# Early PSUM evacuation of the deferred input projections, per-granule weight splitting with a post-statistics hold, and scratch-tag sharing around the layer norm

A Trainium2 kernel in Tile, reviewed for correctness before it was run.

## The reference

~~~python
import math
import jax
import jax.numpy as jnp
from jax import lax
import numpy as np
D_MODEL = 2048
BATCH = 1
SEQ = 256
DEPTH = 4
N_MIXERS = 3
N_META = 16
GRID_W = 64
NA_WIN_ROWS = 8
NA_WIN_COLS = 16
Q_BLOCK = 128
A_HEADS = 16
A_HEAD_DIM = D_MODEL // A_HEADS
A_WIDTH = A_HEADS * A_HEAD_DIM
B_HEADS = 8
B_HEAD_DIM = D_MODEL // (2 * B_HEADS)
B_WIDTH = 2 * B_HEADS * B_HEAD_DIM
C_HEADS = 16
C_KV_HEADS = 4
C_HEAD_DIM = D_MODEL // C_HEADS
C_WIDTH = C_HEADS * C_HEAD_DIM
C_WINDOW = 128
N_A = (DEPTH + 2) // 3
N_B = (DEPTH + 1) // 3
N_C = DEPTH // 3
DEEPNORM_ALPHA = (2 * DEPTH) ** 0.25
DEEPNORM_BETA = (8 * DEPTH) ** -0.25
LN_EPS = 1e-5
RMS_EPS = 1e-5
NEG_INF = -1e30
kernel_name = 'hybrid_na_diff_swa_deepnorm_encoder'
F32 = jnp.float32
def _layer_norm(x, g, b):
    xf = x.astype(F32)
    mu = jnp.mean(xf, -1, keepdims=True)
    var = jnp.mean(jnp.square(xf - mu), -1, keepdims=True)
    y = (xf - mu) * lax.rsqrt(var + LN_EPS) * g.astype(F32) + b.astype(F32)
    return y.astype(x.dtype)
def _alibi_slopes(n_heads):
    return jnp.exp2(-8.0 * jnp.arange(1, n_heads + 1, dtype=F32) / n_heads)
def _na_branch(h, w_in, rpb):
    Bn, L, _ = h.shape
    S = L - N_META
    rows = S // GRID_W
    wr = min(NA_WIN_ROWS, rows)
    H, dh = A_HEADS, A_HEAD_DIM
    proj = jnp.einsum('bld,de->ble', h, w_in)
    q, k, v, z = jnp.split(proj, 4, axis=-1)
    q = q.reshape(Bn, L, H, dh) * (dh ** -0.5)
    k = k.reshape(Bn, L, H, dh)
    v = v.reshape(Bn, L, H, dh)
    qm, km, vm = q[:, :N_META], k[:, :N_META], v[:, :N_META]
    s_mm = jnp.einsum('bqhd,bkhd->bhqk', qm, km).astype(F32)
    p_mm = jax.nn.softmax(s_mm, -1).astype(v.dtype)
    o_meta = jnp.einsum('bhqk,bkhd->bqhd', p_mm, vm)
    qg = q[:, N_META:].reshape(Bn, rows, GRID_W, H, dh)
    kg = k[:, N_META:].reshape(Bn, rows, GRID_W, H, dh)
    vg = v[:, N_META:].reshape(Bn, rows, GRID_W, H, dh)
    row_start = jnp.clip(jnp.arange(rows) - wr // 2, 0, rows - wr)
    col_pos = jnp.arange(GRID_W)
    col_start = jnp.clip(col_pos - NA_WIN_COLS // 2, 0, GRID_W - NA_WIN_COLS)
    col_idx = col_start[:, None] + jnp.arange(NA_WIN_COLS)[None]
    rpb_c = rpb[:, :, col_idx - col_pos[:, None] + NA_WIN_COLS - 1]
    def row_block(r):
        r0 = row_start[r]
        k_rows = lax.dynamic_slice_in_dim(kg, r0, wr, axis=1)
        v_rows = lax.dynamic_slice_in_dim(vg, r0, wr, axis=1)
        k_win = k_rows[:, :, col_idx]
        v_win = v_rows[:, :, col_idx]
        q_row = lax.dynamic_index_in_dim(qg, r, axis=1, keepdims=False)
        dr = r0 + jnp.arange(wr) - r
        bias = jnp.transpose(rpb_c[:, dr + NA_WIN_ROWS - 1], (0, 2, 1, 3))
        s_win = jnp.einsum('bqhd,biqjhd->bhqij', q_row, k_win).astype(F32) + bias[None].astype(F32)
        s_meta = jnp.einsum('bqhd,bkhd->bhqk', q_row, km).astype(F32)
        logits = jnp.concatenate([s_meta, s_win.reshape(Bn, H, GRID_W, wr * NA_WIN_COLS)], -1)
        p = jax.nn.softmax(logits, -1).astype(v.dtype)
        p_meta = p[..., :N_META]
        p_win = p[..., N_META:].reshape(Bn, H, GRID_W, wr, NA_WIN_COLS)
        return (jnp.einsum('bhqk,bkhd->bqhd', p_meta, vm)
                + jnp.einsum('bhqij,biqjhd->bqhd', p_win, v_win))
    o_grid = lax.map(row_block, jnp.arange(rows))
    o_grid = jnp.moveaxis(o_grid, 0, 1).reshape(Bn, S, H, dh)
    o = jnp.concatenate([o_meta, o_grid], 1).reshape(Bn, L, A_WIDTH)
    return o * jax.nn.silu(z)
def _diff_branch(h, w_in, lq1, lk1, lq2, lk2, subln_g, layer_idx):
    Bn, L, _ = h.shape
    S = L - N_META
    H, dh = B_HEADS, B_HEAD_DIM
    lambda_init = 0.8 - 0.6 * math.exp(-0.3 * layer_idx)
    proj = jnp.einsum('bld,de->ble', h, w_in)
    q, k, v, z = jnp.split(proj, 4, axis=-1)
    q = q.reshape(Bn, L, H, 2, dh) * (dh ** -0.5)
    k = k.reshape(Bn, L, H, 2, dh)
    v = v.reshape(Bn, L, H, 2 * dh)
    lam = (jnp.exp(jnp.sum(lq1.astype(F32) * lk1.astype(F32)))
           - jnp.exp(jnp.sum(lq2.astype(F32) * lk2.astype(F32))) + lambda_init)
    slopes = _alibi_slopes(H)
    key_pos = jnp.arange(S)
    def attend(q_blk, bias):
        s = jnp.einsum('bqhjd,bkhjd->bhjqk', q_blk, k).astype(F32) + bias[None, :, None]
        p = jax.nn.softmax(s, -1)
        a = p[:, :, 0] - lam * p[:, :, 1]
        return jnp.einsum('bhqk,bkhe->bqhe', a.astype(v.dtype), v)
    o_meta = attend(q[:, :N_META], jnp.zeros((H, N_META, L), F32))
    n_blk = S // Q_BLOCK
    q_real = q[:, N_META:].reshape(Bn, n_blk, Q_BLOCK, H, 2, dh)
    def block(n):
        q_blk = lax.dynamic_index_in_dim(q_real, n, axis=1, keepdims=False)
        q_pos = n * Q_BLOCK + jnp.arange(Q_BLOCK)
        dist = jnp.abs(q_pos[:, None] - key_pos[None]).astype(F32)
        bias = jnp.concatenate([jnp.zeros((H, Q_BLOCK, N_META), F32),
                                -slopes[:, None, None] * dist[None]], -1)
        return attend(q_blk, bias)
    o_real = lax.map(block, jnp.arange(n_blk))
    o_real = jnp.moveaxis(o_real, 0, 1).reshape(Bn, S, H, 2 * dh)
    o = jnp.concatenate([o_meta, o_real], 1).astype(F32)
    o = o * lax.rsqrt(jnp.mean(jnp.square(o), -1, keepdims=True) + RMS_EPS) * subln_g.astype(F32) * (1.0 - lambda_init)
    o = o.astype(h.dtype).reshape(Bn, L, B_WIDTH)
    return o * jax.nn.silu(z)
def _swa_branch(h, w_in, sink):
    Bn, L, _ = h.shape
    S = L - N_META
    Hk, dh = C_KV_HEADS, C_HEAD_DIM
    G = C_HEADS // C_KV_HEADS
    proj = jnp.einsum('bld,de->ble', h, w_in)
    q, k, v, z = jnp.split(proj, [C_WIDTH, C_WIDTH + Hk * dh, C_WIDTH + 2 * Hk * dh], axis=-1)
    q = q.reshape(Bn, L, Hk, G, dh) * (dh ** -0.5)
    k = k.reshape(Bn, L, Hk, dh)
    v = v.reshape(Bn, L, Hk, dh)
    km, vm = k[:, :N_META], v[:, :N_META]
    sink_l = sink.astype(F32).reshape(Hk, G)
    slopes = _alibi_slopes(C_HEADS).reshape(Hk, G)
    def attend(q_blk, k_blk, v_blk, bias):
        s = jnp.einsum('bqkgd,bskd->bkgqs', q_blk, k_blk).astype(F32) + bias[None]
        sk = jnp.broadcast_to(sink_l[None, :, :, None, None], s.shape[:-1] + (1,))
        p = jax.nn.softmax(jnp.concatenate([s, sk], -1), -1)[..., :-1]
        return jnp.einsum('bkgqs,bskd->bqkgd', p.astype(v_blk.dtype), v_blk)
    o_meta = attend(q[:, :N_META], km, vm, jnp.zeros((Hk, G, N_META, N_META), F32))
    n_blk = S // Q_BLOCK
    span = Q_BLOCK + 2 * C_WINDOW
    pad = ((0, 0), (C_WINDOW, C_WINDOW), (0, 0), (0, 0))
    k_pad = jnp.pad(k[:, N_META:], pad)
    v_pad = jnp.pad(v[:, N_META:], pad)
    q_real = q[:, N_META:].reshape(Bn, n_blk, Q_BLOCK, Hk, G, dh)
    def block(n):
        q0 = n * Q_BLOCK
        q_blk = lax.dynamic_index_in_dim(q_real, n, axis=1, keepdims=False)
        k_win = lax.dynamic_slice_in_dim(k_pad, q0, span, axis=1)
        v_win = lax.dynamic_slice_in_dim(v_pad, q0, span, axis=1)
        q_pos = q0 + jnp.arange(Q_BLOCK)
        k_pos = q0 - C_WINDOW + jnp.arange(span)
        dist = jnp.abs(q_pos[:, None] - k_pos[None])
        valid = (dist <= C_WINDOW) & (k_pos[None] >= 0) & (k_pos[None] < S)
        win_bias = jnp.where(valid[None, None],
                             -slopes[:, :, None, None] * dist.astype(F32)[None, None], NEG_INF)
        bias = jnp.concatenate([jnp.zeros((Hk, G, Q_BLOCK, N_META), F32), win_bias], -1)
        k_blk = jnp.concatenate([km, k_win], 1)
        v_blk = jnp.concatenate([vm, v_win], 1)
        return attend(q_blk, k_blk, v_blk, bias)
    o_real = lax.map(block, jnp.arange(n_blk))
    o_real = jnp.moveaxis(o_real, 0, 1).reshape(Bn, S, Hk, G, dh)
    o = jnp.concatenate([o_meta, o_real], 1).reshape(Bn, L, C_WIDTH)
    return o * jax.nn.silu(z)
def setup_inputs(seed: int = 0) -> dict:
    key = jax.random.key(seed)
    ks = jax.random.split(key, 16)
    nrm = jax.random.normal
    d_in = D_MODEL ** -0.5
    x = nrm(ks[0], (BATCH, SEQ, D_MODEL), F32)
    meta_tokens = nrm(ks[1], (N_META, D_MODEL), F32)
    w_in_a = nrm(ks[2], (N_A, D_MODEL, 4 * A_WIDTH), F32) * d_in
    rpb_a = nrm(ks[3], (N_A, A_HEADS, 2 * NA_WIN_ROWS - 1, 2 * NA_WIN_COLS - 1), F32) * 0.1
    w_in_b = nrm(ks[4], (N_B, D_MODEL, 4 * B_WIDTH), F32) * d_in
    lam_q1_b = nrm(ks[5], (N_B, B_HEAD_DIM), F32) * 0.1
    lam_k1_b = nrm(ks[6], (N_B, B_HEAD_DIM), F32) * 0.1
    lam_q2_b = nrm(ks[7], (N_B, B_HEAD_DIM), F32) * 0.1
    lam_k2_b = nrm(ks[8], (N_B, B_HEAD_DIM), F32) * 0.1
    subln_g_b = 1.0 + 0.02 * nrm(ks[9], (N_B, 2 * B_HEAD_DIM), F32)
    w_in_c = nrm(ks[10], (N_C, D_MODEL, 2 * C_WIDTH + 2 * C_KV_HEADS * C_HEAD_DIM), F32) * d_in
    sink_c = nrm(ks[11], (N_C, C_HEADS), F32)
    w_out = nrm(ks[12], (DEPTH, D_MODEL, D_MODEL), F32) * (D_MODEL ** -0.5) * DEEPNORM_BETA
    ln_g = 1.0 + 0.02 * nrm(ks[13], (DEPTH, D_MODEL), F32)
    ln_b = 0.02 * nrm(ks[14], (DEPTH, D_MODEL), F32)
    return {'x': x, 'meta_tokens': meta_tokens, 'w_in_a': w_in_a, 'rpb_a': rpb_a,
            'w_in_b': w_in_b, 'lam_q1_b': lam_q1_b, 'lam_k1_b': lam_k1_b,
            'lam_q2_b': lam_q2_b, 'lam_k2_b': lam_k2_b, 'subln_g_b': subln_g_b,
            'w_in_c': w_in_c, 'sink_c': sink_c, 'w_out': w_out, 'ln_g': ln_g, 'ln_b': ln_b}
def reference(x, meta_tokens, w_in_a, rpb_a, w_in_b, lam_q1_b, lam_k1_b, lam_q2_b,
              lam_k2_b, subln_g_b, w_in_c, sink_c, w_out, ln_g, ln_b):
    Bn = x.shape[0]
    meta = jnp.broadcast_to(meta_tokens.astype(x.dtype)[None], (Bn, N_META, D_MODEL))
    h = jnp.concatenate([meta, x], axis=1)
    for i in range(DEPTH):
        kind, j = i % N_MIXERS, i // N_MIXERS
        if kind == 0:
            y = _na_branch(h, w_in_a[j], rpb_a[j])
        elif kind == 1:
            y = _diff_branch(h, w_in_b[j], lam_q1_b[j], lam_k1_b[j], lam_q2_b[j],
                             lam_k2_b[j], subln_g_b[j], i)
        else:
            y = _swa_branch(h, w_in_c[j], sink_c[j])
        out = jnp.einsum('ble,ed->bld', y, w_out[i])
        h = _layer_norm(DEEPNORM_ALPHA * h + out, ln_g[i], ln_b[i])
    return h[:, N_META:]
_drawn_inputs = setup_inputs
def setup_inputs(seed=0):
    import zlib
    import numpy as np
    out = dict(_drawn_inputs(seed))
    spreads = {}
    factors = {'rpb_a': 8.0,
     'lam_q1_b': 6.143,
     'lam_k1_b': 3.459,
     'lam_q2_b': 4.277,
     'lam_k2_b': 8.0,
     'subln_g_b': 8.0,
     'sink_c': 8.0}
    for name, (base, spread) in spreads.items():
        noise = np.random.default_rng([zlib.crc32(name.encode()), seed]).standard_normal(out[name].shape)
        drawn = base * np.exp(spread * noise) if base else spread * noise
        out[name] = jnp.asarray(drawn.astype(out[name].dtype))
    for name, factor in factors.items():
        out[name] = (out[name] * factor).astype(out[name].dtype)
    return out
~~~

## The kernel before

This version passed the check below.

Parts that the change does not touch are left out, as marked.

~~~python
import math
from contextlib import ExitStack
import numpy as np
import concourse.bass as bass
import concourse.tile as tile
from concourse import mybir
from concourse._compat import with_exitstack
from concourse.masks import make_identity
F32 = mybir.dt.float32
F32R = mybir.dt.float32r
AF = mybir.ActivationFunctionType
ALU = mybir.AluOpType
AX = mybir.AxisListType
D = 2048
KT = D // 128
SEQ = 256
META = 16
NTOK = SEQ + META
GRID_W = 64
ROWS = SEQ // GRID_W
DEPTH = 4
KINDS = ("A", "B", "C", "A")
NBIAS = 368
ALPHA = (2 * DEPTH) ** 0.25
QSCALE = 128.0 ** -0.5
LAMBDA_INIT = 0.8 - 0.6 * math.exp(-0.3 * 1)
GRAN = 4
CHUNK = 4
LOOKAHEAD = 8
WARM = 8
DEFERRED = 7
TAIL = (8, 10, 11)
SETS = ("h", "y")
PAIR = 2
SCRATCH = 1024
BUFS = {"raw": 3, "wh": LOOKAHEAD // PAIR + 1, "wl": LOOKAHEAD // PAIR + 1, "qh": 2, "ql": 2, "kh": 2, "kl": 2,
        "vs": 2, "ez": 1, "gate": 3, "bias": 2, "s": 3, "nm": 4, "sm": 4, "nm2": 4, "sm2": 4,
        "ph": 1, "pl": 1, "pm": 1, "vm": 2, "ht": 3, "gb": 2, "vh": 2, "vl": 2,
        "os": 2, "sq": 2, "y": 1}
BANKS = {"acc": 3, "sc": 2, "tr": 2, "o": 1}
POS = np.array(
    [r * GRID_W + c for c in range(GRID_W // 2) for r in range(ROWS)]
    + [-1 - i for i in range(META)]
    + [r * GRID_W + c for c in range(GRID_W // 2, GRID_W) for r in range(ROWS)]
)
REAL = POS[POS >= 0]
def in_tiles(kind):
    t = []
    if kind == "A":
        for h in range(16):
            t += [(("q", h), h), (("k", h), 16 + h), (("v", h), 32 + h), (("z", h), 48 + h)]
    elif kind == "B":
        for h in range(8):
# ... lines 54 to 57 left out
    else:
        for g in range(4):
            h = 4 * g
            order = [("q", h), ("q", h + 1), ("z", h), ("q", h + 2), ("z", h + 1),
                     ("q", h + 3), ("z", h + 2), ("z", h + 3)]
            if g == 0:
                order = [("k", 0), ("v", 0), ("k", 1), ("v", 1)] + order
            elif g < 3:
                order[4:4] = [("k", g + 1), ("v", g + 1)]
            t += [((n, i), {"q": 0, "k": 16, "v": 20, "z": 24}[n] + i) for n, i in order]
    return t
def granules(layer):
    out = []
# ... lines 71 to 75 left out
    else:
        for key, e in t[:2]:
            out += [("in", e, k0, key) for k0 in range(0, KT - GRAN, GRAN)]
        out += [("in", e, KT - GRAN, key) for key, e in t[:2]]
        t = t[2:]
    for key, e in t:
        out += [("in", e, k0, key) for k0 in range(0, KT, GRAN)]
    for m in range(3):
        out += [("out", m, k0, ("o", m)) for k0 in range(0, KT - GRAN, GRAN)]
    out += [("out", m, KT - GRAN, ("o", m)) for m in range(3)]
    for m in range(3, KT):
        out += [("out", m, k0, ("o", m)) for k0 in range(0, KT, GRAN)]
    return out
def whole(t):
    return t.rearrange("p a b -> p (a b)")[:, :NTOK]
def grid(t):
    return t[:, :, 0:128]
def wide(t):
    return t.rearrange("p a b -> p (a b)")[:, :NTOK + 2]
def grid_wide(t):
    return t[:, :, 0:130]
class Emit:
    def __init__(self, ctx, tc, wts, xT, bias_a, dist_b, dist_c, lam_in, subln, sink, lnp, out):
        self.nc = nc = tc.nc
        self.tc = tc
        self.wts, self.bias_a, self.out = wts, bias_a, out
        self.sb = ctx.enter_context(tc.tile_pool(name="sb", bufs=1))
        self.ps = ctx.enter_context(tc.tile_pool(name="ps", bufs=1, space=bass.MemoryType.PSUM))
        self.n = 0
        self.tasks = []
        self.slot = 0
        self.ready = {}
        self.raw = []
        self.split = []
        self.seq = []
        self.inputs = (xT, dist_b, dist_c, lam_in, subln, sink, lnp)
    def st(self, shape, dt, tag):
        self.n += 1
        return self.sb.tile(shape, dt, tag=tag, name=f"{tag}_{self.n}", bufs=BUFS.get(tag, 1))
    def pt(self, tag):
        self.n += 1
        return self.ps.tile([128, 512], F32, tag=tag, name=f"{tag}_{self.n}", bufs=BANKS[tag])
    def tok(self, dt, tag):
        return self.st([128, 2, 144], dt, tag)
    def pair(self, s, k):
        t = self.st([128, 2, 2, 144], F32R, f"{SETS[s]}{k}")
        return t[:, 0], t[:, 1], t.rearrange("p s a b -> p s (a b)")[:, :, NTOK:NTOK + 2]
    def ptok(self, tag):
        return self.pt(tag)[:, :288].rearrange("p (a b) -> p a b", b=144)
    def mm3(self, out, lh, ll, rh, rl, start=True, stop=True):
        mm = self.nc.tensor.matmul
        mm(out, lhsT=lh, rhs=rh, start=start, stop=False)
        mm(out, lhsT=lh, rhs=rl, start=False, stop=False)
        mm(out, lhsT=ll, rhs=rh, start=False, stop=stop)
    def hilo(self, src, hi, lo, scale=None):
        nc = self.nc
        if scale is None:
            nc.scalar.copy(out=hi, in_=src)
            nc.vector.tensor_sub(out=lo, in0=src, in1=hi.bitcast(F32))
        else:
            nc.scalar.activation(hi, src, AF.Copy, scale=scale)
            nc.vector.scalar_tensor_tensor(out=lo, in0=src, scalar=scale, in1=hi.bitcast(F32),
                                           op0=ALU.mult, op1=ALU.subtract)
    def column_sums(self, src, view):
        nc = self.nc
        h, l = self.tok(F32R, "sumh"), self.tok(F32R, "suml")
        self.hilo(view(src), view(h), view(l))
        yield
        p = self.ptok("sc")
        nc.tensor.matmul(view(p), lhsT=self.ones_r, rhs=view(h), start=True, stop=False)
        nc.tensor.matmul(view(p), lhsT=self.ones_r, rhs=view(l), start=False, stop=True)
        return p
    def need(self, key, lag):
        while key not in self.ready or self.slot < self.ready[key][0] + lag:
            yield
        return self.ready[key][1]
    def done(self, key, val=None):
        self.ready[key] = (self.slot, val)
    def step(self):
        self.slot += 1
        live = []
        for t in self.tasks:
            try:
                next(t)
                live.append(t)
            except StopIteration:
                pass
        self.tasks = live
    def drain(self, key):
        n = 0
        while key not in self.ready:
            self.step()
            n += 1
            assert n < 1000, key
    def undeferred(self, key):
        if key in self.deferred:
            yield from self.need("exact", 0)
    def load_chunk(self, c):
        raw = self.st([128, CHUNK, GRAN, 128], F32, "raw")
        self.raw.append(raw)
        if c >= 3:
            self.nc.sync.dma_start(out=raw, in_=self.wts[c].rearrange("p (g k c) -> p g k c", g=CHUNK, k=GRAN))
    def load_granules(self, i, j):
        for g in range(i, j):
            if g % CHUNK == 0:
                self.load_chunk(g // CHUNK)
            src = self.wts[g // CHUNK].rearrange("p (g k c) -> p g k c", g=CHUNK, k=GRAN)
            self.nc.sync.dma_start(out=self.raw[g // CHUNK][:, g % CHUNK], in_=src[:, g % CHUNK])
    def split_to(self, n):
        n = min(n, len(self.seq))
        while len(self.split) < n:
            i = len(self.split)
            while len(self.raw) <= i // CHUNK:
                self.load_chunk(len(self.raw))
            g = i % CHUNK
            wh = self.st([128, PAIR, GRAN, 128], F32R, "wh")
            wl = self.st([128, PAIR, GRAN, 128], F32R, "wl")
            step = 1 if i < 3 * CHUNK else PAIR
            for a in range(0, PAIR, step):
                self.hilo(self.raw[i // CHUNK][:, g + a:g + a + step], wh[:, a:a + step], wl[:, a:a + step])
            self.split += [(wh[:, a], wl[:, a]) for a in range(PAIR)]
            if g == 0:
                while len(self.raw) < min(i // CHUNK + 3, self.wts.shape[0]):
                    self.load_chunk(len(self.raw))
    def setup(self, nlayers):
        nc = self.nc
        xT, dist_b, dist_c, lam_in, subln, sink, lnp = self.inputs
        nc.scalar.preload_act_table_set("natural_log_exp_and_others")
        self.seq = [(l,) + g for l in range(nlayers) for g in granules(l)]
        self.ones = self.st([128, 128], F32, "ones")
        nc.vector.memset(self.ones, 1.0)
        warm = self.pt("o")
        for _ in range(WARM):
            nc.tensor.matmul(warm[:, :128], lhsT=self.ones, rhs=self.ones, start=True, stop=True)
        self.uh, self.ul, self.d, self.pre = ([None] * KT for _ in range(4))
        x = self.d = [self.tok(F32, f"d{k}") for k in range(KT)]
        for kc in range(KT // GRAN):
            nc.sync.dma_start(out=whole(x[kc * GRAN]), in_=xT[kc * GRAN])
            self.load_granules(3 * kc, 3 * kc + 1)
            for k in range(kc * GRAN + 1, kc * GRAN + GRAN):
                nc.sync.dma_start(out=whole(x[k]), in_=xT[k])
            self.load_granules(3 * kc + 1, 3 * kc + 3)
        for kc in range(KT // GRAN):
            for k in range(kc * GRAN, kc * GRAN + GRAN):
                self.uh[k], self.ul[k], _ = self.pair(0, k)
                self.hilo(whole(x[k]), whole(self.uh[k]), whole(self.ul[k]))
            self.split_to(min(3 * (kc + 1), LOOKAHEAD))
        self.ident = self.st([128, 128], F32, "ident")
        make_identity(nc, self.ident)
        self.ones_r = self.st([128, 128], F32R, "ones_r")
        nc.scalar.copy(out=self.ones_r, in_=self.ones)
        self.zero = self.st([META, META], F32, "zero")
        nc.gpsimd.memset(self.zero, 0.0)
# ... lines 229 to 248 left out
    def lam_task(self):
# ... lines 250 to 253 left out
                                 self.lam4[:, 2 * j + 1:2 * j + 2])
        yield
        yield
        p = self.pt("tr")
        nc.tensor.matmul(p[:, :2], lhsT=self.ones, rhs=prod, start=True, stop=True)
        yield
        e = self.st([128, 2], F32, "lame")
        nc.scalar.activation(e, p[:, :2], AF.Exp)
        self.nlam = self.st([128, 1], F32, "nlam")
        nc.vector.tensor_sub(self.nlam, e[:, 1:2], e[:, 0:1])
        nc.vector.tensor_scalar_add(self.nlam, self.nlam, -LAMBDA_INIT)
    def rows(self, key, acc, view, l, scale=None):
        nc = self.nc
        if key not in self.deferred:
            return view(acc), None
        negmu, rstd, rstd_q = yield from self.need(("stats", l - 1), 0)
        gb = self.st([128, 2], F32, "gb")
        t = self.tok(F32, "ht")
        with self.tc.high_priority():
            nc.vector.tensor_copy(out=gb, in_=wide(acc)[:, NTOK:])
            with self.tc.issue_after(self.newton.ins):
                nc.vector.scalar_tensor_tensor(out=view(t), in0=view(negmu), scalar=gb[:, 0:1], in1=view(acc),
                                               op0=ALU.mult, op1=ALU.add)
            if scale:
                nc.gpsimd.tensor_scalar_mul(gb[:, 1:2], gb[:, 1:2], scale)
            nc.gpsimd.tensor_tensor(out=view(t), in0=view(t), in1=view(rstd_q if scale else rstd), op=ALU.mult)
        yield
        return view(t), gb[:, 1:2]
    def add_col(self, out, x, b):
        if b is None:
            self.nc.scalar.copy(out=out, in_=x)
        else:
            self.nc.scalar.activation(out, x, AF.Identity, bias=b)
    def evac_split(self, key, acc, scale, view, l):
        n = key[0]
        x, b = yield from self.rows(key, acc, view, l, scale)
        hi, lo = self.tok(F32R, n + "h"), self.tok(F32R, n + "l")
        if b is None:
            self.hilo(x, view(hi), view(lo), scale)
        else:
            self.add_col(view(hi), x, b)
            self.nc.vector.scalar_tensor_tensor(out=view(lo), in0=x, scalar=b, in1=view(hi).bitcast(F32),
                                                op0=ALU.add, op1=ALU.subtract)
        f = lambda t: t.rearrange("p a b -> p (a b)")
        self.done(key, (f(hi), f(lo)))
    def evac_gate(self, key, acc, view, l):
        nc = self.nc
        x, b = yield from self.rows(key, acc, view, l)
        ez, zc = self.tok(F32, "ez"), self.tok(F32, "gate")
        self.add_col(view(zc), x, b)
        nc.scalar.activation(view(ez), view(zc), AF.Exp, scale=-1.0)
        nc.gpsimd.tensor_scalar(out=view(ez), in0=view(ez), scalar1=1.0, scalar2=1.0, op0=ALU.mult, op1=ALU.add)
        yield
        nc.vector.reciprocal(view(ez), view(ez))
        nc.gpsimd.tensor_tensor(out=view(zc), in0=view(zc), in1=view(ez), op=ALU.mult)
        self.done(key, zc)
    def finish(self, k, y, view):
# ... lines 311 to 315 left out
        self.done(("y", k))
    def stack(self, src, tag, low):
        t = self.st([96, src.shape[1]], F32R, tag)
        self.nc.scalar.copy(out=t, in_=src)
# ... lines 320 to 322 left out
    def meta_tile(self):
        self.meta.reverse()
        return self.meta[0]
    def thrice(self, tag, src):
        shape = list(src.shape[:-1]) + [3, 32]
        n = src.shape[-1]
# ... lines 329 to 333 left out
        return t.rearrange("p a b -> p (a b)") if len(shape) == 3 else t.rearrange("p t a b -> p t (a b)")
    def on_in(self, l, key, acc, last):
        nc = self.nc
        n, i = key
        kind = KINDS[l]
        view = grid if last and n in "qz" else whole
        if n == "q":
            if kind == "A":
                self.tasks.append(self.attn_a(i, last))
            elif kind == "B" and i % 2 == 0:
                self.tasks.append(self.attn_b(i // 2))
            elif kind == "C":
                self.tasks.append(self.attn_c(i))
            yield from self.evac_split(key, acc, QSCALE, view, l)
        elif n == "k":
            yield from self.evac_split(key, acc, None, view, l)
        elif n == "v":
            if kind == "C":
                self.tasks.append(self.vt_c(i))
            x, b = yield from self.rows(key, acc, view, l)
            vs = self.tok(F32, "vs")
            flat = vs.rearrange("p a b -> p (a b)")
            if kind == "A":
                nc.gpsimd.memset(flat[:, NTOK:], 0.0)
            self.add_col(whole(vs), x, b)
            self.done(key, flat)
        else:
            yield from self.evac_gate(key, acc, view, l)
    def attn_a(self, h, last):
        nc, ident = self.nc, self.ident
        bias = self.st([128, NBIAS], F32, "bias")
        nc.sync.dma_start(out=bias, in_=self.bias_a[self.layer // 3, h])
        s = self.st([128, 2, 192], F32, "s")
        nc.gpsimd.memset(s[:, 1, NBIAS - 192:], 0.0)
        if not last:
            s2 = self.meta_tile()
        yield from self.undeferred(("q", h))
        qh, ql = yield from self.need(("q", h), 2)
        kh, kl = yield from self.need(("k", h), 2)
        sc = self.pt("sc")
        part = (slice(0, 192), slice(192, NBIAS), slice(NBIAS, NBIAS + META))
        for t, ks in enumerate((slice(0, 192), slice(96, 272))):
            qs = slice(144 * t, 144 * t + 128)
            self.mm3(sc[:, part[t]], qh[:, qs], ql[:, qs], kh[:, ks], kl[:, ks])
        ms = slice(128, 144)
        if not last:
            self.mm3(sc[:META, part[2]], qh[:, ms], ql[:, ms], kh[:, ms], kl[:, ms])
        yield
        nm, sm = self.st([128, 2], F32, "nm"), self.st([128, 2], F32, "sm")
        p = (s[:, 0], s[:, 1, :NBIAS - 192])
        for t in range(2):
            nc.vector.tensor_tensor_reduce(out=p[t], in0=sc[:, part[t]], in1=bias[:, part[t]],
                                           scale=-1.0, scalar=3.0e38, op0=ALU.add, op1=ALU.min,
                                           accum_out=nm[:, t:t + 1])
        if not last:
            p2, nm2, sm2 = s2[:META, 32:48], self.st([META, 1], F32, "nm2"), self.st([META, 1], F32, "sm2")
            nc.vector.tensor_tensor_reduce(out=p2, in0=sc[:META, part[2]], in1=self.zero,
                                           scale=-1.0, scalar=3.0e38, op0=ALU.add, op1=ALU.min, accum_out=nm2)
        for t in range(2):
            nc.scalar.activation(p[t], p[t], AF.Exp, bias=nm[:, t:t + 1], scale=-1.0, accum_out=sm[:, t:t + 1])
        if not last:
            nc.scalar.activation(p2, p2, AF.Exp, bias=nm2, scale=-1.0, accum_out=sm2)
        yield
        nc.vector.reciprocal(sm, sm)
# ... lines 398 to 410 left out
        yield
        ph, pl = self.st([96, 400], F32R, "ph"), self.st([96, 400], F32R, "pl")
        self.hilo(tr[:96, :n], ph[:, :n], pl[:, :n])
        tr = self.pt("tr")
        nc.tensor.transpose(tr[:96, 0:128], s[:, 1, 96:192], ident)
        vs = yield from self.need(("v", h), 1)
        for c in range(3):
            nc.tensor.transpose(tr[:96, 128 + c * 128:256 + c * 128], vs[:, c * 96:(c + 1) * 96], ident)
        yield
        vh, vl = self.st([96, 512], F32R, "vh"), self.st([96, 512], F32R, "vl")
        self.hilo(tr[:96], vh, vl)
        yield
        yield
        o = self.ptok("o")
        v = [slice(128 + c * 128, 256 + c * 128) for c in range(3)]
        self.mm3(grid(o) if last else whole(o), vh[:, v[1]], vl[:, v[1]], ph[:, 128:n], pl[:, 128:n], stop=False)
        self.mm3(o[:, 0, 0:128], vh[:, v[0]], vl[:, v[0]], ph[:, 0:128], pl[:, 0:128], start=False, stop=False)
        self.mm3(o[:, 1, 0:128], vh[:, v[2]], vl[:, v[2]], vh[:, 0:128], vl[:, 0:128], start=False)
        gate = yield from self.need(("z", h), 0)
        yield from self.need("exact", 0)
        yield
        view = grid if last else whole
        y = self.tok(F32, "y")
        nc.vector.tensor_mul(view(y), view(o), view(gate))
        self.finish(h, y, view)
    def attn_b(self, h):
        nc, ident = self.nc, self.ident
        bias = self.st([128, 2, NTOK], F32, "bias")
        nc.gpsimd.tensor_scalar(out=bias, in0=self.dist, scalar1=-(2.0 ** (-8.0 * (h + 1) / 8)), scalar2=0.0, op0=ALU.mult, op1=ALU.add)
        tiles = ((0, 128, slice(0, 128)), (1, 128, slice(144, 272)), (2, META, slice(128, 144)))
        e, sums = [], []
        for j in range(2):
            yield from self.undeferred(("q", 2 * h + j))
            qh, ql = yield from self.need(("q", 2 * h + j), 2)
            kh, kl = yield from self.need(("k", 2 * h + j), 2)
            s = self.st([128, 2, NTOK], F32, "s")
            t2 = self.meta_tile()
            s2 = t2[:META]
            nm, sm = self.st([128, 2], F32, "nm"), self.st([128, 2], F32, "sm")
            nm2, sm2 = self.st([META, 1], F32, "nm2"), self.st([META, 1], F32, "sm2")
            for t, rows, qs in tiles:
                sc = self.pt("sc")
                self.mm3(sc[:rows, :NTOK], qh[:, qs], ql[:, qs], kh[:, :NTOK], kl[:, :NTOK])
                yield
                dst = s[:, t] if t < 2 else s2
                b = bias[:, t] if t < 2 else self.zero[:, 0:1].to_broadcast([META, NTOK])
                m_ = nm[:, t:t + 1] if t < 2 else nm2
                a_ = sm[:, t:t + 1] if t < 2 else sm2
                nc.vector.tensor_tensor_reduce(out=dst, in0=sc[:rows, :NTOK], in1=b, scale=-1.0, scalar=3.0e38,
                                               op0=ALU.add, op1=ALU.min, accum_out=m_)
                nc.scalar.activation(dst, dst, AF.Exp, bias=m_, scale=-1.0, accum_out=a_)
            yield
            nc.vector.reciprocal(sm, sm)
            nc.vector.reciprocal(sm2, sm2)
            if j:
                nc.vector.tensor_mul(sm, sm, self.nlam.to_broadcast([128, 2]))
                nc.vector.tensor_mul(sm2, sm2, self.nlam[:META])
            e.append((s, s2))
            first = t2 if j == 0 else first
            sums.append((sm, sm2))
        (s, s2), (u, u2) = e
        (r, r2), (w, w2) = sums
        for t in range(2):
# ... lines 474 to 498 left out
        for i in range(2):
# ... lines 500 to 506 left out
            self.hilo(tr[:, :256], vh, vl)
            values.append((vh, vl, self.stack(tr[:96, 256:384], "vm", 32)))
        yield
        yield
        os_, sq = [], []
        for i in range(2):
            o = self.ptok("sc" if i else "o")
            vh, vl, vm = values[i]
            for c in range(2):
                cs = slice(c * 128, (c + 1) * 128)
                self.mm3(whole(o), vh[:, cs], vl[:, cs], ph[:, c], pl[:, c], start=(c == 0), stop=False)
            nc.tensor.matmul(whole(o), lhsT=vm, rhs=pm, start=False, stop=True)
            yield
            os_.append(self.tok(F32, "os"))
            nc.scalar.copy(out=whole(os_[i]), in_=whole(o))
            sq.append(self.tok(F32, "sq"))
            nc.scalar.activation(whole(sq[i]), whole(os_[i]), AF.Square)
        nc.gpsimd.tensor_tensor(out=whole(sq[0]), in0=whole(sq[0]), in1=whole(sq[1]), op=ALU.add)
        ss = yield from self.column_sums(sq[0], whole)
        yield
        rs = yield from self.rsqrt(whole(ss), 1.0 / 256)
        for i in range(2):
            gate = yield from self.need(("z", 2 * h + i), 0)
            yield from self.need("exact", 0)
            nc.gpsimd.tensor_tensor(out=whole(gate), in0=whole(gate), in1=rs, op=ALU.mult)
            yield
            y = self.tok(F32, "y")
            nc.vector.scalar_tensor_tensor(out=whole(y), in0=whole(os_[i]), scalar=self.gcol[:, i:i + 1],
                                           in1=whole(gate), op0=ALU.mult, op1=ALU.mult)
            self.finish(2 * h + i, y, whole)
    def rsqrt(self, src, scale, view=None):
        nc = self.nc
        x, y, t = (whole(self.tok(F32, "rs" + c)) for c in "xyt")
        nc.scalar.activation(y, src, AF.Ln, bias=1e-5, scale=scale)
        nc.scalar.activation(y, y, AF.Exp, scale=-0.5)
        nc.vector.tensor_scalar(out=x, in0=src, scalar1=scale, scalar2=1e-5, op0=ALU.mult, op1=ALU.add)
        nc.vector.scalar_tensor_tensor(out=t, in0=y, scalar=-0.5, in1=y, op0=ALU.mult, op1=ALU.mult)
        nc.vector.tensor_mul(t, t, x)
        nc.vector.scalar_tensor_tensor(out=y, in0=t, scalar=1.5, in1=y, op0=ALU.add, op1=ALU.mult)
        return y
        yield
    def vt_c(self, g):
        nc = self.nc
        yield from self.undeferred(("v", g))
        vs = yield from self.need(("v", g), 2)
        tr = self.pt("tr")
        nc.tensor.transpose(tr[:, 0:128], vs[:, 0:128], self.ident)
        nc.tensor.transpose(tr[:, 128:256], vs[:, 144:272], self.ident)
        nc.tensor.transpose(tr[:96, 256:384], self.thrice("v_mid", vs[:, 128:144]), self.ident)
        yield
        vh, vl = self.st([128, 256], F32R, "vh"), self.st([128, 256], F32R, "vl")
        self.hilo(tr[:, :256], vh, vl)
        self.done(("vt", g), (vh, vl, self.stack(tr[:96, 256:384], "vm", 32)))
    def attn_c(self, h):
        nc, ident = self.nc, self.ident
        g = h // 4
        bias = self.st([128, 2, NTOK], F32, "bias")
        nc.gpsimd.tensor_scalar(out=bias, in0=self.dist, scalar1=-(2.0 ** (-8.0 * (h + 1) / 16)), scalar2=0.0, op0=ALU.mult, op1=ALU.add)
        s = self.st([128, 2, NTOK + 1], F32, "s")
        s2 = self.meta_tile()[:META, :META + 1]
        nc.gpsimd.tensor_copy(s[:, 0, NTOK:], self.sinkn[:, h:h + 1])
        nc.gpsimd.tensor_copy(s[:, 1, NTOK:], self.sinkn[:, h:h + 1])
        nc.gpsimd.tensor_copy(s2[:, META:], self.sinkn[:META, h:h + 1])
        nm, sm = self.st([128, 2], F32, "nm"), self.st([128, 2], F32, "sm")
        nm2, sm2 = self.st([META, 1], F32, "nm2"), self.st([META, 1], F32, "sm2")
        yield from self.undeferred(("q", h))
        qh, ql = yield from self.need(("q", h), 2)
        kh, kl = yield from self.need(("k", g), 2)
        ms = slice(128, 144)
        scs = []
        for t, qs in enumerate((slice(0, 128), slice(144, 272))):
            sc = self.pt("sc")
            self.mm3(sc[:, :NTOK], qh[:, qs], ql[:, qs], kh[:, :NTOK], kl[:, :NTOK])
            if t:
                self.mm3(sc[:META, NTOK:NTOK + META], qh[:, ms], ql[:, ms], kh[:, ms], kl[:, ms])
            scs.append(sc)
        yield
        for t in range(2):
            nc.vector.tensor_tensor_reduce(out=s[:, t, :NTOK], in0=scs[t][:, :NTOK], in1=bias[:, t], scale=-1.0,
                                           scalar=self.sinkn[:, h:h + 1], op0=ALU.add, op1=ALU.min,
                                           accum_out=nm[:, t:t + 1])
        nc.vector.tensor_tensor_reduce(out=s2[:, :META], in0=scs[1][:META, NTOK:NTOK + META], in1=self.zero[:, :META],
                                       scale=-1.0, scalar=self.sinkn[:META, h:h + 1], op0=ALU.add, op1=ALU.min,
                                       accum_out=nm2)
        for t in range(2):
            nc.scalar.activation(s[:, t], s[:, t], AF.Exp, bias=nm[:, t:t + 1], scale=-1.0, accum_out=sm[:, t:t + 1])
        nc.scalar.activation(s2, s2, AF.Exp, bias=nm2, scale=-1.0, accum_out=sm2)
        yield
        nc.vector.reciprocal(sm, sm)
        for t in range(2):
            nc.vector.tensor_scalar_mul(s[:, t, :NTOK], s[:, t, :NTOK], sm[:, t:t + 1])
        nc.vector.reciprocal(sm2, sm2)
        nc.vector.tensor_scalar_mul(s2[:, :META], s2[:, :META], sm2)
        yield
        s_mid = self.thrice("s_mid", s[:, :, 128:160])
        nc.gpsimd.tensor_copy(out=self.meta_mid[:META, :, :META], in_=s2[:, :META].unsqueeze(1).to_broadcast([META, 3, META]))
        s2_mid = self.meta_mid.rearrange("p a b -> p (a b)")
        tr, tr2 = self.pt("tr"), self.pt("tr")
# ... lines 605 to 628 left out
    def residual(self, l, m, view):
# ... lines 630 to 637 left out
        yield
    def on_out(self, l, m, acc, view, last):
        nc = self.nc
        r = view(self.d[m])
# ... lines 642 to 671 left out
    def accum(self, l, m, view, last):
# ... lines 673 to 677 left out
        if not last:
            g = self.lnp[:, l, m, 0:1]
            uh, ul, gb = self.pair(l % 2, m)
            nc.scalar.activation(whole(uh), d, AF.Copy, scale=g)
            nc.vector.scalar_tensor_tensor(out=whole(ul), in0=d, scalar=g, in1=whole(uh).bitcast(F32),
                                           op0=ALU.mult, op1=ALU.subtract)
            nc.gpsimd.tensor_copy(out=gb, in_=self.lnhl[:, l, m].bitcast(F32))
            self.uh[m], self.ul[m] = uh, ul
        sq = view(self.s2) if m == 0 else view(self.tok(F32, "sq"))
        nc.scalar.activation(sq, d, AF.Square)
        if m == 0:
            nc.gpsimd.tensor_copy(view(self.s1), d)
        elif m < KT - 1 or not last:
            eng = nc.gpsimd if m < KT - 1 else nc.vector
            eng.tensor_tensor(out=view(self.s1), in0=view(self.s1), in1=d, op=ALU.add)
            eng.tensor_tensor(out=view(self.s2), in0=view(self.s2), in1=sq, op=ALU.add)
        self.lastsq = sq
        self.done(("d", l, m))
    def norm_stats(self, l, view, last):
        nc = self.nc
        s1, s2, d, sq = view(self.s1), view(self.s2), view(self.d[KT - 1]), self.lastsq
        yield
        if last:
            p1, p2 = self.ptok("sc"), self.ptok("sc")
            nc.tensor.matmul(view(p1), lhsT=self.ones, rhs=s1, start=True, stop=False)
            nc.tensor.matmul(view(p2), lhsT=self.ones, rhs=s2, start=True, stop=False)
            nc.tensor.matmul(view(p1), lhsT=self.ones, rhs=d, start=False, stop=True)
            nc.tensor.matmul(view(p2), lhsT=self.ones, rhs=sq, start=False, stop=True)
        else:
            p1, p2 = self.ptok("sc"), self.ptok("sc")
            with self.tc.high_priority():
                for p, s, tags in ((p1, s1, ("sumh", "suml")), (p2, s2, ("rsx", "rsy"))):
                    h, lo = (view(self.tok(F32R, n)) for n in tags)
                    self.hilo(s, h, lo)
                    nc.tensor.matmul(view(p), lhsT=self.ones_r, rhs=h, start=True, stop=False)
                    nc.tensor.matmul(view(p), lhsT=self.ones_r, rhs=lo, start=False, stop=True)
        stats = [self.tok(F32, n) for n in ("negmu", "rstd", "rstdq")]
        negmu, rstd, rstd_q = (view(t) for t in stats)
        x, t = (view(self.tok(F32, "rs" + c)) for c in "xt")
        with self.tc.high_priority():
            nc.scalar.activation(t, view(p1), AF.Square, scale=1.0 / D)
            nc.vector.tensor_scalar_mul(negmu, view(p1), -1.0 / D)
            self.variance = nc.vector.scalar_tensor_tensor(out=x, in0=view(p2), scalar=1.0 / D, in1=t,
                                                           op0=ALU.mult, op1=ALU.subtract)
            nc.scalar.activation(rstd, x, AF.Ln, bias=1e-5)
            nc.scalar.activation(rstd, rstd, AF.Exp, scale=-0.5)
            nc.vector.scalar_tensor_tensor(out=t, in0=rstd, scalar=-0.5, in1=rstd, op0=ALU.mult, op1=ALU.mult)
            nc.vector.scalar_tensor_tensor(out=t, in0=x, scalar=1e-5, in1=t, op0=ALU.add, op1=ALU.mult)
            self.newton = nc.vector.scalar_tensor_tensor(out=rstd, in0=t, scalar=1.5, in1=rstd, op0=ALU.add, op1=ALU.mult)
            if not last:
                nc.scalar.activation(rstd_q, rstd, AF.Copy, scale=QSCALE)
        self.done(("stats", l), stats)
    def normalise(self, l):
        nc = self.nc
        negmu, rstd, _ = yield from self.need(("stats", l - 1), 0)
        self.nh, self.nl = [None] * KT, [None] * KT
        for k in range(KT):
            g, b = self.lnp[:, l - 1, k, 0:1], self.lnp[:, l - 1, k, 1:2]
            t = whole(self.d[k])
            nc.gpsimd.tensor_tensor(out=t, in0=t, in1=whole(negmu), op=ALU.add)
            with self.tc.issue_after(self.newton.ins):
                nc.vector.scalar_tensor_tensor(out=t, in0=t, scalar=g, in1=whole(rstd), op0=ALU.mult, op1=ALU.mult)
            yield
            self.nh[k], self.nl[k], _ = self.pair(l % 2, k)
            nc.scalar.activation(whole(self.nh[k]), t, AF.Identity, bias=b)
            nc.vector.scalar_tensor_tensor(out=whole(self.nl[k]), in0=t, scalar=b, in1=whole(self.nh[k]).bitcast(F32),
                                           op0=ALU.add, op1=ALU.subtract)
        self.done(("normalised", l))
    def norm_last(self, l):
        nc = self.nc
        negmu, rstd = (grid(t) for t in self.ready[("stats", l)][1][:2])
        scaled = []
        for j in range(0, KT, 2 * GRAN):
            o = self.st([128, 2 * GRAN, 2, 128], F32, "raw")
            for i in range(2 * GRAN):
                k = j + i
                h = grid(self.d[k])
                g, b = self.lnp[:, l, k, 0:1], self.lnp[:, l, k, 1:2]
                eng = nc.gpsimd if k >= TAIL[0] else nc.vector
                before = self.variance if k < 3 else self.newton if k == 3 else scaled[k - 3]
                with self.tc.issue_after(before.ins):
                    eng.tensor_tensor(out=h, in0=h, in1=negmu, op=ALU.add)
                eng = nc.gpsimd if k >= TAIL[1] else nc.vector
                scaled.append(eng.tensor_tensor(out=h, in0=h, in1=rstd, op=ALU.mult))
                if k < TAIL[2]:
                    nc.scalar.activation(o[:, i], h, AF.Identity, bias=b, scale=g)
# ... lines 764 to 862 left out
def kernel(x, meta_tokens, w_in_a, rpb_a, w_in_b, lam_q1_b, lam_k1_b, lam_q2_b, lam_k2_b,
# ... lines 864 to 886 left out
    args = [nc.dram_tensor(n, v.shape, mybir.dt.from_np(v.dtype), kind="ExternalInput").ap()
            for n, v in arrays.items()]
    args.append(nc.dram_tensor("out_h", (KT // GRAN, 128, GRAN, SEQ), F32, kind="ExternalOutput").ap())
# ... lines 890 to 897 left out
~~~

## The change

The change frees the `acc` PSUM banks of the deferred projections at once. ScalarE copies each accumulator with its two layer-norm columns into one of seven `ht` tiles, and the mean/rstd correction is applied later, in SBUF, when "exact" is signalled. Weight splitting goes from pairs to single granules. The first five splits traced after the statistics are issued behind `self.exp` and `self.newton`, so that they do not delay the layer-norm chain. Sharing scratch tags and using smaller split tiles pays for the larger `ht` pool.

~~~diff
--- before.py
+++ after.py
@@ -30,13 +30,13 @@
 WARM = 8
 DEFERRED = 7
 TAIL = (8, 10, 11)
 SETS = ("h", "y")
-PAIR = 2
+HOLD = 5
 SCRATCH = 1024
-BUFS = {"raw": 3, "wh": LOOKAHEAD // PAIR + 1, "wl": LOOKAHEAD // PAIR + 1, "qh": 2, "ql": 2, "kh": 2, "kl": 2,
+BUFS = {"raw": 3, "wh": LOOKAHEAD + 1, "wl": LOOKAHEAD + 1, "qh": 2, "ql": 2, "kh": 2, "kl": 2,
         "vs": 2, "ez": 1, "gate": 3, "bias": 2, "s": 3, "nm": 4, "sm": 4, "nm2": 4, "sm2": 4,
-        "ph": 1, "pl": 1, "pm": 1, "vm": 2, "ht": 3, "gb": 2, "vh": 2, "vl": 2,
+        "ph": 1, "pl": 1, "pm": 1, "vm": 2, "ht": DEFERRED, "gb": 2, "vh": 2, "vl": 2,
         "os": 2, "sq": 2, "y": 1}
 BANKS = {"acc": 3, "sc": 2, "tr": 2, "o": 1}
 POS = np.array(
     [r * GRID_W + c for c in range(GRID_W // 2) for r in range(ROWS)]
@@ -105,8 +105,9 @@
         self.tasks = []
         self.slot = 0
         self.ready = {}
         self.raw = []
+        self.hold = 0
         self.split = []
         self.seq = []
         self.inputs = (xT, dist_b, dist_c, lam_in, subln, sink, lnp)
     def st(self, shape, dt, tag):
@@ -166,11 +167,8 @@
         while key not in self.ready:
             self.step()
             n += 1
             assert n < 1000, key
-    def undeferred(self, key):
-        if key in self.deferred:
-            yield from self.need("exact", 0)
     def load_chunk(self, c):
         raw = self.st([128, CHUNK, GRAN, 128], F32, "raw")
         self.raw.append(raw)
         if c >= 3:
@@ -186,16 +184,19 @@
         while len(self.split) < n:
             i = len(self.split)
             while len(self.raw) <= i // CHUNK:
                 self.load_chunk(len(self.raw))
-            g = i % CHUNK
-            wh = self.st([128, PAIR, GRAN, 128], F32R, "wh")
-            wl = self.st([128, PAIR, GRAN, 128], F32R, "wl")
-            step = 1 if i < 3 * CHUNK else PAIR
-            for a in range(0, PAIR, step):
-                self.hilo(self.raw[i // CHUNK][:, g + a:g + a + step], wh[:, a:a + step], wl[:, a:a + step])
-            self.split += [(wh[:, a], wl[:, a]) for a in range(PAIR)]
-            if g == 0:
+            src = self.raw[i // CHUNK][:, i % CHUNK]
+            wh = self.st([128, GRAN, 128], F32R, "wh")
+            wl = self.st([128, GRAN, 128], F32R, "wl")
+            with ExitStack() as order:
+                if self.hold:
+                    self.hold -= 1
+                    for x in (self.newton, self.exp):
+                        order.enter_context(self.tc.issue_after(x.ins))
+                self.hilo(src, wh, wl)
+            self.split.append((wh, wl))
+            if i % CHUNK == 0:
                 while len(self.raw) < min(i // CHUNK + 3, self.wts.shape[0]):
                     self.load_chunk(len(self.raw))
     def setup(self, nlayers):
         nc = self.nc
@@ -265,21 +266,19 @@
     def rows(self, key, acc, view, l, scale=None):
         nc = self.nc
         if key not in self.deferred:
             return view(acc), None
-        negmu, rstd, rstd_q = yield from self.need(("stats", l - 1), 0)
-        gb = self.st([128, 2], F32, "gb")
         t = self.tok(F32, "ht")
-        with self.tc.high_priority():
-            nc.vector.tensor_copy(out=gb, in_=wide(acc)[:, NTOK:])
-            with self.tc.issue_after(self.newton.ins):
-                nc.vector.scalar_tensor_tensor(out=view(t), in0=view(negmu), scalar=gb[:, 0:1], in1=view(acc),
-                                               op0=ALU.mult, op1=ALU.add)
-            if scale:
-                nc.gpsimd.tensor_scalar_mul(gb[:, 1:2], gb[:, 1:2], scale)
-            nc.gpsimd.tensor_tensor(out=view(t), in0=view(t), in1=view(rstd_q if scale else rstd), op=ALU.mult)
-        yield
-        return view(t), gb[:, 1:2]
+        nc.scalar.copy(out=wide(t), in_=wide(acc))
+        yield from self.need("exact", 0)
+        negmu, rstd, rstd_q = self.ready[("stats", l - 1)][1]
+        g, b = wide(t)[:, NTOK:NTOK + 1], wide(t)[:, NTOK + 1:]
+        nc.vector.scalar_tensor_tensor(out=view(t), in0=view(negmu), scalar=g, in1=view(t), op0=ALU.mult, op1=ALU.add)
+        if scale:
+            nc.gpsimd.tensor_scalar_mul(b, b, scale)
+        nc.gpsimd.tensor_tensor(out=view(t), in0=view(t), in1=view(rstd_q if scale else rstd), op=ALU.mult)
+        yield
+        return view(t), b
     def add_col(self, out, x, b):
         if b is None:
             self.nc.scalar.copy(out=out, in_=x)
         else:
@@ -366,9 +365,8 @@
         s = self.st([128, 2, 192], F32, "s")
         nc.gpsimd.memset(s[:, 1, NBIAS - 192:], 0.0)
         if not last:
             s2 = self.meta_tile()
-        yield from self.undeferred(("q", h))
         qh, ql = yield from self.need(("q", h), 2)
         kh, kl = yield from self.need(("k", h), 2)
         sc = self.pt("sc")
         part = (slice(0, 192), slice(192, NBIAS), slice(NBIAS, NBIAS + META))
@@ -439,9 +437,8 @@
         nc.gpsimd.tensor_scalar(out=bias, in0=self.dist, scalar1=-(2.0 ** (-8.0 * (h + 1) / 8)), scalar2=0.0, op0=ALU.mult, op1=ALU.add)
         tiles = ((0, 128, slice(0, 128)), (1, 128, slice(144, 272)), (2, META, slice(128, 144)))
         e, sums = [], []
         for j in range(2):
-            yield from self.undeferred(("q", 2 * h + j))
             qh, ql = yield from self.need(("q", 2 * h + j), 2)
             kh, kl = yield from self.need(("k", 2 * h + j), 2)
             s = self.st([128, 2, NTOK], F32, "s")
             t2 = self.meta_tile()
@@ -535,9 +532,9 @@
                                            in1=whole(gate), op0=ALU.mult, op1=ALU.mult)
             self.finish(2 * h + i, y, whole)
     def rsqrt(self, src, scale, view=None):
         nc = self.nc
-        x, y, t = (whole(self.tok(F32, "rs" + c)) for c in "xyt")
+        x, y, t = (whole(self.tok(F32, n)) for n in ("rsx", "sumh", "rst"))
         nc.scalar.activation(y, src, AF.Ln, bias=1e-5, scale=scale)
         nc.scalar.activation(y, y, AF.Exp, scale=-0.5)
         nc.vector.tensor_scalar(out=x, in0=src, scalar1=scale, scalar2=1e-5, op0=ALU.mult, op1=ALU.add)
         nc.vector.scalar_tensor_tensor(out=t, in0=y, scalar=-0.5, in1=y, op0=ALU.mult, op1=ALU.mult)
@@ -546,9 +543,8 @@
         return y
         yield
     def vt_c(self, g):
         nc = self.nc
-        yield from self.undeferred(("v", g))
         vs = yield from self.need(("v", g), 2)
         tr = self.pt("tr")
         nc.tensor.transpose(tr[:, 0:128], vs[:, 0:128], self.ident)
         nc.tensor.transpose(tr[:, 128:256], vs[:, 144:272], self.ident)
@@ -568,9 +564,8 @@
         nc.gpsimd.tensor_copy(s[:, 1, NTOK:], self.sinkn[:, h:h + 1])
         nc.gpsimd.tensor_copy(s2[:, META:], self.sinkn[:META, h:h + 1])
         nm, sm = self.st([128, 2], F32, "nm"), self.st([128, 2], F32, "sm")
         nm2, sm2 = self.st([META, 1], F32, "nm2"), self.st([META, 1], F32, "sm2")
-        yield from self.undeferred(("q", h))
         qh, ql = yield from self.need(("q", h), 2)
         kh, kl = yield from self.need(("k", g), 2)
         ms = slice(128, 144)
         scs = []
@@ -695,9 +690,8 @@
         self.done(("d", l, m))
     def norm_stats(self, l, view, last):
         nc = self.nc
         s1, s2, d, sq = view(self.s1), view(self.s2), view(self.d[KT - 1]), self.lastsq
-        yield
         if last:
             p1, p2 = self.ptok("sc"), self.ptok("sc")
             nc.tensor.matmul(view(p1), lhsT=self.ones, rhs=s1, start=True, stop=False)
             nc.tensor.matmul(view(p2), lhsT=self.ones, rhs=s2, start=True, stop=False)
@@ -705,9 +699,9 @@
             nc.tensor.matmul(view(p2), lhsT=self.ones, rhs=sq, start=False, stop=True)
         else:
             p1, p2 = self.ptok("sc"), self.ptok("sc")
             with self.tc.high_priority():
-                for p, s, tags in ((p1, s1, ("sumh", "suml")), (p2, s2, ("rsx", "rsy"))):
+                for p, s, tags in ((p1, s1, ("sumh", "suml")), (p2, s2, ("rsx", "rst"))):
                     h, lo = (view(self.tok(F32R, n)) for n in tags)
                     self.hilo(s, h, lo)
                     nc.tensor.matmul(view(p), lhsT=self.ones_r, rhs=h, start=True, stop=False)
                     nc.tensor.matmul(view(p), lhsT=self.ones_r, rhs=lo, start=False, stop=True)
@@ -719,15 +713,18 @@
             nc.vector.tensor_scalar_mul(negmu, view(p1), -1.0 / D)
             self.variance = nc.vector.scalar_tensor_tensor(out=x, in0=view(p2), scalar=1.0 / D, in1=t,
                                                            op0=ALU.mult, op1=ALU.subtract)
             nc.scalar.activation(rstd, x, AF.Ln, bias=1e-5)
-            nc.scalar.activation(rstd, rstd, AF.Exp, scale=-0.5)
+            self.exp = nc.scalar.activation(rstd, rstd, AF.Exp, scale=-0.5)
             nc.vector.scalar_tensor_tensor(out=t, in0=rstd, scalar=-0.5, in1=rstd, op0=ALU.mult, op1=ALU.mult)
             nc.vector.scalar_tensor_tensor(out=t, in0=x, scalar=1e-5, in1=t, op0=ALU.add, op1=ALU.mult)
             self.newton = nc.vector.scalar_tensor_tensor(out=rstd, in0=t, scalar=1.5, in1=rstd, op0=ALU.add, op1=ALU.mult)
             if not last:
                 nc.scalar.activation(rstd_q, rstd, AF.Copy, scale=QSCALE)
+        self.hold = HOLD
         self.done(("stats", l), stats)
+        return
+        yield
     def normalise(self, l):
         nc = self.nc
         negmu, rstd, _ = yield from self.need(("stats", l - 1), 0)
         self.nh, self.nl = [None] * KT, [None] * KT
~~~

## The check

The check is the build for the chip, then a run in the instruction-level simulator with its race detector on. The run must end, and the outputs must be finite and agree with the reference within bounds. The ways it can end:

A. it passes
B. a data race: two accesses to the same memory (SBUF, PSUM or DRAM) that nothing orders, a PSUM bank conflict among them
C. a semaphore race: a wait that different increments can meet, or an increment or clear that is not ordered with a wait and can change what the wait sees
D. deadlock or hang: instructions wait on each other for ever, whether the build finds the cycle, the simulator stops, or the run times out
E. NaN or inf turns up in an output or on the way
F. wrong values: finite, but they differ from the reference by more than the check allows
G. a read of memory that was never written or still holds another tile's data, or an access out of bounds
H. the build refuses the kernel: no space, an operand or instruction that the hardware rules do not allow, or a check of the builder such as low-precision accumulation
I. the chip stops the program with an error

## The review, before the run

**SBUF space.** `ht` goes from 3 to 7 tiles of 2·144·4 = 1152 bytes, which adds 4608. `wh` and `wl` each go from 5·4096 to 9·2048, which saves 2·2048 = 4096. Dropping `rsy` saves 1152, and `gb` is no longer used. The total shrinks, so space is safe. PSUM stays at 3+2+2+1 = 8 banks.

**Weight splits.** Nine single slots serve a lookahead of eight. Raw chunks are still fetched when `i % CHUNK == 0`, so chunk c+3 is requested only after all four granules of chunk c have been traced. The list entry is now the tile rather than a slice, with the same [128, GRAN, 128] shape. `hilo` already takes bare tiles elsewhere (`self.hilo(tr[:96], vh, vl)`). Safe.

**Hold.** `issue_after` adds an edge from the ScalarE copy to `self.exp` and from the VectorE subtract to `self.newton`. Both are traced before any held split. They depend on output tiles whose splits were traced earlier, and on `sc` banks whose users were also traced earlier. No cycle found.

**Scratch tags.** In `norm_stats`, `lo` now lives in `rst`. The later `t` in `rst` waits for the matmul that reads `lo`, which does not depend on `t`. In `rsqrt`, `y` takes `sumh` after the ones matmul has read `h`, because `src` is that matmul's result. The value lives until the second gate multiply. The next head's `column_sums` should come well after that, since its projections follow this head's. Safe.

**Removed yields.** `norm_stats` read `self.lastsq` before its old `yield`, so the last `accum` had already been traced by then. The dropped `undeferred` calls are covered: `done(("q", h))` now comes only after `need("exact", 0)` inside `rows`. Statistics precede "exact" through `normalise`. The seven deferred tiles need at most two each of q, k and v in layers 2 and 3, which matches the buffer counts.

**Extent of the early copy.** This is the place that deserves the least trust. `rows` now does `nc.scalar.copy(out=wide(t), in_=wide(acc))`, which reads columns 0..273 of the accumulator whatever `view` is. The old code read only `view(acc)` and the two columns from `NTOK`.

In the last layer `on_in` selects `view = grid if last and n in "qz" else whole`. Beside `grid` stands `grid_wide`, `t[:, :, 0:130]`. On the [2, 144] layout it covers columns 0..129 and 144..273. Its last two columns are 272 and 273, exactly where `pair` keeps the layer-norm columns.

No shown line calls `grid_wide`. Its natural use is the elided projection loop, as the matmul extent for deferred q and z tiles of the last layer. Such a matmul leaves columns 130..143 of the accumulator unwritten; these are meta tokens 2..15, which the last layer does not need for q or z.

Layer 3 is kind A, and its first seven tiles are q0, k0, v0, z0, q1, k1, v1. Three of them (q0, z0, q1) would take this path. Their `acc` banks were last used by other accumulators, so those 14 columns hold an earlier tile's bytes. The Trainium skill's PSUM page says a `first_mm` matmul clears written bits and not data, so a start flag does not initialise them.

The copied garbage would never reach the output, since later reads go through `grid` and the two columns. The simulator refuses the read itself, however. The kernel is otherwise careful on this point: `on_in` clears `flat[:, NTOK:]` before a transpose reads it.

The suspicion closes only if the elided loop writes the full `wide` extent for every deferred tile. In that case `grid_wide` would have no visible purpose.

**Numerics.** The algebra is unchanged: (acc + negmu·g)·rstd + b, with b scaled for q. Moving the accumulator through an fp32 SBUF tile loses nothing significant.

Chances: A 0.26, B 0.02, C 0.01, D 0.06, E 0.03, F 0.03, G 0.55, H 0.03, I 0.01.

Forecast: G

## The result

The version read memory that it had not written, or went out of bounds.

~~~text
RuntimeError: Attempt to read data for psum tensor acc_3671_19714 (id: 488) accessed memory that's potentially conflicting with
  - acc_3624_19455 (line 118, id: 483)
~~~

## The repair

A later version passed the same check. Against the failing version:

~~~diff
--- before.py
+++ after.py
@@ -262,19 +262,20 @@
         nc.scalar.activation(e, p[:, :2], AF.Exp)
         self.nlam = self.st([128, 1], F32, "nlam")
         nc.vector.tensor_sub(self.nlam, e[:, 1:2], e[:, 0:1])
         nc.vector.tensor_scalar_add(self.nlam, self.nlam, -LAMBDA_INIT)
     def rows(self, key, acc, view, l, scale=None):
         nc = self.nc
         if key not in self.deferred:
             return view(acc), None
         t = self.tok(F32, "ht")
-        nc.scalar.copy(out=wide(t), in_=wide(acc))
+        both = grid_wide if view is grid else wide
+        nc.scalar.copy(out=both(t), in_=both(acc))
         yield from self.need("exact", 0)
         negmu, rstd, rstd_q = self.ready[("stats", l - 1)][1]
         g, b = wide(t)[:, NTOK:NTOK + 1], wide(t)[:, NTOK + 1:]
         nc.vector.scalar_tensor_tensor(out=view(t), in0=view(negmu), scalar=g, in1=view(t), op0=ALU.mult, op1=ALU.add)
         if scale:
             nc.gpsimd.tensor_scalar_mul(b, b, scale)
         nc.gpsimd.tensor_tensor(out=view(t), in0=view(t), in1=view(rstd_q if scale else rstd), op=ALU.mult)
         yield
         return view(t), b
~~~

## Why

The fault is the extent of the early copy in `rows`: `nc.scalar.copy(out=wide(t), in_=wide(acc))`. `wide` covers flat columns 0..273 of the accumulator, whichever `view` the caller passed.

In the last layer `on_in` picks `view = grid if last and n in "qz" else whole`. For those tiles the matching extent with the two layer-norm columns is `grid_wide`, `t[:, :, 0:130]`. On the [2, 144] layout it covers columns 0..129 and 144..273, which is 260 of the 274. The 14 columns 130..143 are missing.

If the projection writes only `grid_wide`, those 14 fp32 columns (56 bytes per partition) keep the bytes of an earlier tile of tag `acc`, which has three banks. The copy then asks for all 274 columns of `acc_3671_19714`, and the simulator finds bytes still owned by `acc_3624_19455`. The "line 118" in the message, counted from the diff's hunk headers, is the `return self.ps.tile(...)` in `pt`. It marks where the older tile was allocated, not where the fault lies.

The earlier version stayed inside the written part. It read `wide(acc)[:, NTOK:]` (columns 272 and 273) and `view(acc)` (under `grid`, columns 0..127 and 144..271). In earlier layers `view` is `whole`, which the repair still pairs with `wide`.

The repair chooses `both = grid_wide if view is grid else wide` and copies `both(t)` from `both(acc)`. The source then lies in columns 0..129 and 144..273. The destination leaves columns 130..143 of `t` unwritten, and nothing reads them. `g` and `b` are columns 272 and 273, and every later access goes through `view(t)`. This is a cure: the needless read is gone, and no filler write was added to hide it.

The repair touches nothing else. The hold, the single-granule splits, the shared `rsx`/`sumh`/`rst` scratch, the removed `undeferred` calls and the seven `ht` slots all remain in the version that passed, so none of them caused this failure by itself.

Three things are not settled. The matmul that fills `acc` stands in lines left out, so its `grid_wide` extent is inferred from the message, from the otherwise unused helper and from the repair. The message names neither the instruction that read nor the deferred q or z tile that was being read, so the link to the copy in `rows` rests on the repair. Initialising the 14 columns, or projecting the full width, should also stop the refusal; neither was run.

## On a chip

Probably only the checker objects. The Trainium skill's PSUM page says an accumulation's first matmul clears status bits and leaves unwritten bytes readable, so the copy would bring 14 stale columns into `ht`, and the code never reads them again through `grid`. No chip run is shown.

## The review in hindsight

The review was right in letter and in place. The deciding step was to compare the read extent of the new copy with the smallest extent a producer might write: "reads columns 0..273 of the accumulator whatever `view` is", set against `grid_wide` at 0..129 and 144..273. It then asked what an otherwise unused helper was for, and separated a harmless value from a refused read.

One detail was firmer than its support. The review names q0, z0 and q1 as the tiles at risk, which presumes that `self.deferred` holds the first seven tiles in projection order. That definition is left out, and the message does not identify the tile. The forecast needs only one deferred q or z tile in the last layer, so the conclusion does not depend on the exact list.

## What to carry to other kernels

When several narrow PSUM reads are replaced by one wide evacuation, compare the copy's columns with what the producing matmuls write in every variant, the last layer's trimmed one included. A reused PSUM slot keeps an earlier tile's bytes wherever the new tile was not written, and the simulator refuses to read them even if the values are never used. Here, narrowing the copy to the written extent removed the fault; with such a repair, check that later reads of the destination stay inside that extent too.
